# A change to a kernel

A Trainium2 kernel in raw Bass. Each change is traced through the code before it is run; then its result is given, and at the end why.

## The inputs

From the reference program:

~~~python
D_MODEL = 1024
BATCH = 1
SEQ = 256
DEPTH = 1
CHUNK = 64
EPS = 1e-6
LRU_WIDTH = D_MODEL
LRU_HEADS = 8
LRU_HEAD_DIM = LRU_WIDTH // LRU_HEADS
LRU_CONV = 4
LRU_C = 8.0
CONV_WIDTH = D_MODEL
CONV_GROUPS = 8
CONV_K = 3
N_BRANCHES = 2
IN_COLS = 2 * LRU_WIDTH + 3 * CONV_WIDTH + N_BRANCHES * D_MODEL
PEER_HEADS = 8
PEER_NKEYS = 128
PEER_N = PEER_NKEYS * PEER_NKEYS
PEER_DKEY = 256
PEER_HALF = PEER_DKEY // 2
PEER_TOPK = 16
PEER_BLOCK = 128
DEPTH_2 = 2
N_MIXERS = 4
ROPE_THETA = 500000.0
Q_BLOCK = 128
LN_EPS = 1e-5
RMS_EPS = 1e-6
MAX_POS_OFFSET = 4096
DIFF_HEADS = 8
DIFF_HEAD_DIM = 64
FOX_HEADS = 16
FOX_HEAD_DIM = 64
MLA_HEADS = 16
MLA_NOPE = 64
MLA_ROPE = 32
MLA_V = 64
MLA_Q_RANK = 384
MLA_KV_RANK = 256
MOBA_HEADS = 16
MOBA_HEAD_DIM = 64
MOBA_BLOCK = 256
MOBA_TOPK = 3
MOBA_Q_CHUNK = 32
PARTIAL_ROT = 64 // 4
D_FF = 2816
CONV_WIDTH_2 = 3
DEEPNORM_ALPHA = (2 * DEPTH_2) ** 0.25
DEEPNORM_BETA = (8 * DEPTH_2) ** -0.25
_drawn_inputs = setup_inputs
def setup_inputs(seed=0):
    out = dict(first_inputs(seed))
    for name, value in second_inputs(seed + 1).items():
        if name != "x":
            out[name + "_2"] = value
    return out
def setup_inputs(seed=0):
    import zlib
    import numpy as np
    out = dict(_drawn_inputs(seed))
    spreads = {}
    factors = {'b_a': 37.703,
     'b_x': 25.341,
     'diff_lambda_q2_2': 8.0,
     'diff_lambda_k2_2': 8.0,
     'diff_subln_g_2': 86.277,
     'ffn_conv_b_2': 8.0,
     'diff_lambda_q1_2': 64.0,
     'diff_lambda_k1_2': 8.0}
    for name, (base, spread) in spreads.items():
        noise = np.random.default_rng([zlib.crc32(name.encode()), seed]).standard_normal(out[name].shape)
        drawn = base * np.exp(spread * noise) if base else spread * noise
        out[name] = __import__('jax').numpy.asarray(drawn.astype(out[name].dtype))
    for name, factor in factors.items():
        out[name] = (out[name] * factor).astype(out[name].dtype)
    return out
~~~

## The kernel

This version passes the check below. Parts that the changes do not touch are left out, as marked.

~~~python
import math
from contextlib import ExitStack
import numpy as np
import concourse.bass as bass
from concourse import mybir
F32 = mybir.dt.float32
F32R = mybir.dt.float32r
I32 = mybir.dt.int32
U32 = mybir.dt.uint32
ALU = mybir.AluOpType
ACT = mybir.ActivationFunctionType
AX = mybir.AxisListType
SEQ, D = 256, 1024
PARTS = 128
TB = SEQ // PARTS
KC = D // PARTS
# ... lines 17 to 19 left out
HEADS, NKEYS, TOPK = 8, 128, 16
# ... lines 21 to 26 left out
GELU_C, GELU_A = math.sqrt(2.0 / math.pi), 0.044715
TWO_PI_PARTS = (6.28125, 0.0019350051879882812, 3.019916050561733e-07)
ROUND = 1.5 * 2.0 ** 23
G1, CA, CAB, BA, BX, LAM, CB, G2, SP4, NSP4, HBA, HBX = 0, 1, 5, 6, 7, 8, 9, 12, 13, 14, 15, 16
# ... lines 31 to 36 stand in the diff
        self.eng, self.sem, self.base, self.n = eng, sem, 0, 0
        self.it, self.per = None, 0
    def enter(self, it, per, rounds_before=0):
        self.it, self.per = it, per
# ... lines 41 to 44 left out
        self.base, self.n, self.it = self.start + rounds * self.per, 0, None
    def step(self, ins):
        ins.then_inc(self.sem, 1)
        self.n += 1
        return ins
    def wait(self):
        if self.it is None:
            self.eng.wait_ge(self.sem, self.base + self.n)
        else:
            self.eng.wait_ge(self.sem, (self.it - self.first) * self.per + (self.base + self.n))
# ... lines 55 to 61 stand in the diff
RING = 4
def start_of(phase):
    count = 0
    for name, n in STREAM:
# ... lines 66 to 69 left out
class Piece:
    def __init__(self, phase, k, it=0, per=0):
        assert per % RING == 0 or isinstance(it, int)
        self.n = (start_of(phase) if phase else 0) + k
        self.it, self.per = it, per
        if isinstance(it, int):
            self.n, self.it, self.per = self.n + it * per, 0, 0
    @property
    def slot(self):
        return self.n % RING
    @property
    def before(self):
        return self.n // RING if isinstance(self.it, int) else self.it * (self.per // RING) + self.n // RING
    @property
    def count(self):
        return self.n // RING + 1 if isinstance(self.it, int) else self.it * (self.per // RING) + (self.n // RING + 1)
    @property
    def loads(self):
        return 16 * self.count if isinstance(self.it, int) else self.it * (16 * self.per // RING) + 16 * (self.n // RING + 1)
    def later(self, k):
        p = Piece(None, 0)
        p.n, p.it, p.per = self.n + k, self.it, self.per
        return p
# ... lines 93 to 99 stand in the diff
    return Piece(f"ffn{l}", 3 * n if n else 1, it, 12)
def piece_out(l, n, it=0):
    return Piece(f"ffn{l}", 3 * n + 4 if n < FF_CHUNKS - 1 else 3 * n + 2, it, 12)
def build(nc, x, w_mix, w_gate, w_out, w_query, keys, u_tab, v_tab, diff_qk, diff_v, diff_out,
          fox_qk, fox_v, fox_f, fox_out, mask_in, ffn_in, ffn_out, consts_in, params_in, ffn_params_in,
          rows_in, subln_in, lambdas_in, forget_bias_in, positions_in, h_saved, out):
    ctx = ExitStack()
    with ctx:
        def sb(name, shape, dt=F32):
            return ctx.enter_context(nc.sbuf_tensor(name, shape, dt))
        def sem(name):
            return ctx.enter_context(nc.semaphore(name))
# ... lines 112 to 115 left out
        xh = sb("xh", [PARTS, KC * SEQ], F32R)
        xl = sb("xl", [PARTS, KC * SEQ], F32R)
        yh = sb("yh", [PARTS, 2 * SEQ], F32R)
        yl = sb("yl", [PARTS, 2 * SEQ], F32R)
# ... lines 120 to 124 left out
        arena = sb("arena", [PARTS, ARENA])
        ps = ctx.enter_context(nc.psum_tensor("ps", [PARTS, 8 * HALF], F32))
        def bank(b, lo=0, n=HALF):
            return ps[:, b * HALF + lo:b * HALF + lo + n]
        def cols(t, p, lo=0, n=D):
            return t[:, p.slot * D + lo:p.slot * D + lo + n]
        def part(lo, n):
            return arena[:, lo:lo + n]
        def at(t, start, n):
# ... lines 134 to 139 stand in the diff
        perm = consts[:, PERM:PERM + PARTS]
        iota = consts[:, IOTA:IOTA + PARTS]
        freq = consts[:, FREQ:FREQ + 1]
# ... lines 143 to 145 left out
        coef = [h_tok[:, SEQ * n:SEQ * n + SEQ] for n in range(2)]
# ... lines 147 to 149 left out
        mask = part(23040, 512)
        ones256 = part(23552, SEQ)
        ones = part(23552, PARTS)
        rope = part(23808, 2 * SEQ)
        h_back = part(24320, TB * D)
# ... lines 155 to 175 left out
        posu = part(7552, 64).bitcast(U32)
        digit = part(7616, 64).bitcast(U32)
        digitf = part(7680, 64)
# ... lines 179 to 184 stand in the diff
        qk = [part(8192 + 512 * n, 512) for n in range(2)]
        qkr = [part(9216 + 512 * n, 512) for n in range(2)]
        rot = part(10240, 512)
# ... lines 188 to 207 left out
        slot_loaded, slot_high, slot_low, slot_done = (
            [sem(f"slot_{what}{s}") for s in range(RING)] for what in ("loaded", "high", "low", "done"))
        x_loaded, consts_loaded, small_loaded = sem("x_loaded"), sem("consts_loaded"), sem("small_loaded")
        keys_loaded, rows_loaded, pos_loaded = sem("keys_loaded"), sem("rows_loaded"), sem("pos_loaded")
        stored, bias_loaded, mask_loaded = sem("stored"), sem("bias_loaded"), sem("mask_loaded")
        h_kept, h_back_loaded = sem("h_kept"), sem("h_back_loaded")
        turned_high, xc_high, merged_high, coef_high = (
            sem(n) for n in ("turned_high", "xc_high", "merged_high", "coef_high"))
        xc_low, merged_low, coef_low = (sem(n) for n in ("xc_low", "merged_low", "coef_low"))
        dve_steps, act_steps = sem("dve_steps"), sem("act_steps")
        pool_ready = sem("pool_ready")
        h_ready, sumsq_ready, var_ready, rstd_ready = (sem(n) for n in ("h_ready", "sumsq_ready", "var_ready", "rstd_ready"))
        normed, turned, xT_ready = sem("normed"), sem("turned"), sem("xT_ready")
        lam_neg, lam_exp, params_ready = sem("lam_neg"), sem("lam_exp"), sem("params_ready")
        pst_ready, xc_ready, vb_ready, cv_done = (sem(n) for n in ("pst_ready", "xc_ready", "vb_ready", "cv_done"))
        bb_used, sq_ready, inner_ready, tg_ready = (sem(n) for n in ("bb_used", "sq_ready", "inner_ready", "tg_ready"))
        ga_used, tm_ready, tm_used, ri_ready = (sem(n) for n in ("ga_used", "tm_ready", "tm_used", "ri_ready"))
        tt_ready, decay_ready, m_ready, root_ready = (sem(n) for n in ("tt_ready", "decay_ready", "m_ready", "root_ready"))
        merged_ready = sem("merged_ready")
        q_ready, score_done, sc_ready, sc_used = (sem(n) for n in ("q_ready", "score_done", "sc_ready", "sc_used"))
        shifted_ready, exp_ready, sel_ready, sel_turned, chosen_ready = (
# ... lines 229 to 234 stand in the diff
        for kind in ("diff", "fox"):
            att_sems.append({n: sem(f"{kind}_{n}") for n in (
                "v_ready", "qk_ready", "rotated", "rope_done", "scores_done", "max_ready", "probs_ready",
                "mixed_ready", "turned", "turned_ready", "pv_done", "osq_ready", "ovar_ready",
                "orstd_ready", "o_ready", "masked")})
        fz_ready, fexp_ready, bias_ready = (sem(n) for n in ("fz_ready", "fexp_ready", "bias_ready"))
        ffn_sems = [{n: sem(f"ffn{l}_{n}") for n in ("conv_ready", "silu_ready", "hid_ready", "hid_high", "hid_low")} for l in range(2)]
        block = ctx.enter_context(nc.Block())
        def rounds(eng, n, body):
            body(0)
            with eng.Fori(1, n) as it:
                body(it)
        def opening(it):
            return isinstance(it, int) and it == 0
        def following(it, e):
            return (it, 1) if e == 0 else (it + 1, 0)
        def all_pairs(eng, body, n=4, chain=None, steps=0, last_steps=0):
            body(0, 0)
            body(0, 1)
            with eng.Fori(1, n - 1) as it:
# ... lines 255 to 257 left out
                body(it, 1)
            if chain:
                chain.leave(n - 2)
# ... lines 261 to 270 stand in the diff
            with eng.Fori(0, 4) as it:
                if chain:
                    chain.enter(it, 4 * steps)
                for n in range(1, 5):
                    step(n, it)
            if chain:
                chain.leave(4)
            for n in range(17, FF_CHUNKS):
                step(n, 0)
        @block.sync
        def _(sp):
            def load(p, src, n=D):
                if not (isinstance(p.before, int) and p.before == 0):
                    sp.wait_ge(slot_low[p.slot], p.before)
                sp.dma_start(cols(raw, p, 0, n), src).then_inc(slot_loaded[p.slot], 16)
            def pick(t, i):
                return t[i] if isinstance(i, int) else t[bass.ds(i, 1)].rearrange("o p n -> (o p) n")
            def mix_round(c):
                for g in range(MIX_GROUPS):
                    load(Piece("mix", g, c, 8), pick(w_mix[g], c))
                load(Piece("mix", 7, c, 8), pick(w_gate, c), 2 * PARTS)
            rounds(sp, KC, mix_round)
# ... lines 293 to 317 stand in the diff
                if kind == "fox":
                    load(Piece("fox_f", 0), fox_f)
                with sp.Fori(0, 4) as it:
                    for n in range(4):
                        load(Piece(f"{kind}_qk", n, it, 4), pick(qk_src, it * 4 + n))
                for k in range(KC):
                    load(Piece(f"{kind}_out", k), out_src[k])
            def ffn_weights(l):
                def step(n, it):
                    if n < FF_CHUNKS - 1:
                        load(piece_gate(l, n + 1, it), pick(ffn_in[l], it * 8 + (2 * n + 2)))
                        load(piece_up(l, n + 1, it), pick(ffn_in[l], it * 8 + (2 * n + 3)))
                    load(piece_out(l, n, it), pick(ffn_out[l], it * 4 + n))
                load(piece_gate(l, 0), ffn_in[l][0])
                load(piece_up(l, 0), ffn_in[l][1])
                ffn_steps(sp, step)
# ... lines 334 to 337 left out
            for b in range(TB):
                sp.wait_ge(normed, 6 * TB + b + 1)
                sp.dma_start(out[:, b, :], h_tok[:, b * D:(b + 1) * D]).then_inc(stored, 16)
            sp.wait_ge(stored, 16 * TB)
        @block.gpsimd
        def _(pool):
# ... lines 344 to 353 left out
            with pool.Fori(0, HEADS) as it:
# ... lines 355 to 358 left out
        def _(a):
# ... lines 360 to 364 left out
            a.dma_start(subln[:, :], subln_in.partition_broadcast(PARTS)).then_inc(small_loaded, 16)
            a.dma_start(lambdas, lambdas_in.partition_broadcast(PARTS)).then_inc(small_loaded, 16)
            def load_rows(first, n):
                for r in range(n):
                    a.dma_start(rows[:, r * D:(r + 1) * D], rows_in[first + r:first + r + 1, :].partition_broadcast(PARTS)
# ... lines 370 to 377 left out
            def take_high(p, n=D):
# ... lines 379 to 381 left out
                a.activation(cols(high, p, 0, n), cols(raw, p, 0, n), ACT.Copy).then_inc(slot_high[p.slot], 1)
# ... lines 383 to 385 left out
            def evacuate_turned(k, gain=None):
                for n in range(4):
                    a.wait_ge(turned, 4 * k + n + 1)
                    if gain is None:
                        ins = a.activation(turned_part(xh, n), bank(n).rearrange("p (c t) -> p c t", c=4), ACT.Copy)
                    else:
                        for i in range(4):
                            c = 4 * (n % 2) + i
                            ins = a.activation(turned_part(xh, n)[:, i], bank(n, i * PARTS, PARTS), ACT.Copy,
# ... lines 395 to 399 left out
            for n in range(RING):
                take_high(Piece("mix", n))
# ... lines 402 to 410 left out
            def mix_round(c):
                later = not isinstance(c, int)
                piece = [Piece("mix", g, c, 8) for g in range(8)]
# ... lines 414 to 418 left out
                a.activation(vb_sb, bank(1, 0, SEQ), ACT.Copy).then_inc(vb_ready, 1)
# ... lines 420 to 422 left out
                a.activation(chunk_of(yh, 0), xc, ACT.Copy).then_inc(xc_high, 1)
# ... lines 424 to 437 left out
                if later:
                    a.wait_ge(merged_ready, c)
# ... lines 440 to 446 left out
            for c in range(KC):
                if c == KC - 1:
                    take_root(KC)
                a.wait_ge(merged_ready, c + 1)
                a.activation(chunk_of(xh, c), part(M_OUT + c * SEQ, SEQ), ACT.Copy).then_inc(merged_high, 1)
            for c in range(KC):
# ... lines 453 to 458 stand in the diff
                    a.wait_ge(slot_done[p.slot], p.count)
                    if it >= 1:
                        a.wait_ge(score_done, it)
                    a.activation(qs[:, q * SEQ:(q + 1) * SEQ], bank(4 + q, 0, SEQ), ACT.Copy).then_inc(q_ready, 1)
                    if 4 * it + q < 15:
                        ahead(p)
                a.wait_ge(score_done, it + 1)
                if it >= 2:
                    a.wait_ge(sc_used, it - 1)
# ... lines 468 to 485 stand in the diff
                if not first:
# ... lines 487 to 504 stand in the diff
            gelu_block(1, first=True)
            take_high(piece_v(0))
            coef_high_part(0, first=True)
# ... lines 508 to 514 stand in the diff
            sum_squares(2, False)
            evacuate_turned(2)
            load_rows(1, 2)
            a.wait_ge(angle_ready, 1)
            a.activation(rope, angles, ACT.Sin).then_inc(rope_ready, 1)
            def attention(kind, s):
                for k in range(KC):
                    ahead(Piece(f"{kind}_v", k))
                for b in range(4):
                    ins = a.activation(v_tok[:, b * HALF:(b + 1) * HALF], bank(b), ACT.Copy)
# ... lines 525 to 529 left out
                def qk_out(it, e):
                    k_piece = Piece(f"{kind}_qk", 2 * e + 1, it, 4)
                    a.wait_ge(slot_done[k_piece.slot], k_piece.count)
                    if not opening(it):
                        a.wait_ge(s["rope_done" if kind == "diff" else "scores_done"], it * 2 + (e - 1))
                    a.activation(qk[e], bank(4), ACT.Copy).then_inc(s["qk_ready"], 1)
                def pair(it, e, last=False):
# ... lines 537 to 547 left out
                    if kind == "diff":
                        a.activation(pT[:, 0:384], bank(6, 0, 384), ACT.Copy).then_inc(s["turned_ready"], 1)
# ... lines 550 to 553 left out
                    else:
                        for m in range(2):
                            ins = a.activation(pT[:, m * 384:m * 384 + 384], bank(5 + m, 0, 384), ACT.Copy)
# ... lines 557 to 563 left out
            def ffn(l):
                s = ffn_sems[l]
                def hidden(n, it=0, first=False):
# ... lines 567 to 574 left out
                    a.activation(chunk_of(yh, n % 2), hid[n % 2], ACT.Copy).then_inc(s["hid_high"], 1)
                def step(n, it):
                    if n + 1 < FF_CHUNKS:
                        hidden(n + 1, it, first=(opening(it) and n == 0))
                    ahead(piece_out(l, n, it))
                hidden(0, first=True)
                ffn_steps(a, step)
# ... lines 582 to 598 left out
        def _(pe):
# ... lines 600 to 608 left out
            def products(dst, left, right, start, stop):
                pe.matmul(dst, left[1], right[0], start=start, stop=False)
                pe.matmul(dst, left[0], right[1], start=False, stop=False)
                return pe.matmul(dst, left[0], right[0], start=False, stop=stop)
            def project_in(p, dst):
                pe.wait_ge(slot_low[p.slot], p.count)
                for k in range(KC):
                    ins = products(dst, (cols(high, p, k * PARTS, PARTS), cols(low, p, k * PARTS, PARTS)),
                                   (chunk_of(xh, k), chunk_of(xl, k)), k == 0, k == KC - 1)
# ... lines 618 to 631 left out
            pe.wait_ge(xT_ready, 4)
            def mix_round(c):
# ... lines 634 to 637 left out
                for g, (dst, free) in enumerate(dsts):
                    if later and free is not None:
                        pe.wait_ge(free, c)
                    project_in(Piece("mix", g, c, 8), dst)
                gate = Piece("mix", 7, c, 8)
# ... lines 643 to 646 left out
                for n in range(2):
                    ins = products(bank(5, n * SEQ, SEQ), (cols(high, gate, n * PARTS, PARTS), cols(low, gate, n * PARTS, PARTS)),
                                   (chunk_of(yh, 0), chunk_of(yl, 0)), True, True)
                ins.then_inc(slot_done[gate.slot], 1)
            rounds(pe, KC, mix_round)
            for k in range(KC):
                pe.wait_ge(merged_low, k + 1)
                project_out(Piece("mix_out", k), xh, xl, k, k == 0, k == KC - 1)
# ... lines 655 to 664 stand in the diff
                for q in range(4):
                    pe.wait_ge(q_ready, 4 * it + q + 1)
                    for t in range(TB):
                        ins = pe.matmul(bank(2 * (it % 2) + t, q * PARTS, PARTS),
# ... lines 669 to 677 stand in the diff
                for t in range(TB):
                    ins = pe.transpose(bank(n // 2, (n % 2) * SEQ + t * PARTS, PARTS),
                                       sel[:, n * SEQ + t * PARTS:n * SEQ + (t + 1) * PARTS], ident)
                if n != 0:
                    ins.then_inc(sel_turned, 1)
            def scatter_round(it):
# ... lines 684 to 690 stand in the diff
                    ins.then_inc(scat_done, 1)
            rounds(pe, SEQ // 16, scatter_round)
            def expert_step(j, it):
# ... lines 694 to 705 stand in the diff
                pe.wait_ge(xT_ready, 4 * k_turn)
                for k in range(KC):
                    project_out(Piece(f"{kind}_v", k), xh, xl, k, k == 0, k == KC - 1)
# ... lines 709 to 715 left out
                def pair(it, e, last=False):
# ... lines 717 to 719 left out
                    if not opening(it):
# ... lines 721 to 725 left out
                    for m in range(2):
                        for t in range(TB):
                            dst = bank(2 * e + m, t * SEQ, SEQ)
                            if kind == "fox":
                                pe.matmul(dst, ones, at(bias_rows, it * 4 * SEQ + (2 * e + m) * SEQ, SEQ),
                                          start=True, stop=False)
                            ins = pe.matmul(dst, src[64 * m:64 * m + 64, t * PARTS:(t + 1) * PARTS],
# ... lines 733 to 738 left out
                    if kind == "diff":
# ... lines 740 to 742 left out
                        for n, (t, k) in enumerate(((0, 0), (1, 0), (1, 1))):
                            ins = pe.transpose(bank(6, n * PARTS, PARTS), att[:, t * SEQ + k * PARTS:t * SEQ + (k + 1) * PARTS], ident)
                        ins.then_inc(s["turned"], 1)
                    else:
                        pe.wait_ge(s["probs_ready"], n1)
                        for m in range(2):
                            for n, (t, k) in enumerate(((0, 0), (1, 0), (1, 1))):
# ... lines 750 to 753 left out
                    if not (opening(it) and e == 0):
                        pe.wait_ge(s["o_ready"], it * 2 + e)
                    if kind == "diff":
                        for t, terms in enumerate((((0, 0),), ((1, 0), (2, 1)))):
                            for n, k in terms:
                                ins = pe.matmul(bank(7, t * PARTS, PARTS), pT[:, n * PARTS:(n + 1) * PARTS],
                                                at(v_tok, it * 2 * PARTS + (k * D + e * PARTS), PARTS),
                                                start=(n < 2), stop=(n != 1))
                    else:
                        for m in range(2):
                            for t, terms in enumerate((((0, 0),), ((1, 0), (2, 1)))):
                                for n, k in terms:
                                    ins = pe.matmul(bank(7, (2 * m + t) * 64, 64), pT[:, m * 384 + n * PARTS:m * 384 + (n + 1) * PARTS],
                                                    at(v_tok, it * 4 * 64 + (k * D + (2 * e + m) * 64), 64),
# ... lines 768 to 776 left out
                pe.wait_ge(xT_ready, 4 * k_turn + 4)
                for k in range(KC):
                    project_out(Piece(f"{kind}_out", k), xh, xl, k, k == 0, k == KC - 1)
            def ffn(l, k_turn):
                s = ffn_sems[l]
                turn(k_turn, h_tok, 3 + 2 * l)
                pe.wait_ge(xT_ready, 4 * k_turn + 4)
# ... lines 784 to 786 left out
                def step(n, it):
                    if n + 1 < FF_CHUNKS:
                        if not (opening(it) and n == 0):
                            pe.wait_ge(s["hid_ready"], it * 4 + n)
                        gate_and_up(n + 1, it)
                    pe.wait_ge(s["hid_low"], it * 4 + (n + 1))
                    project_out(piece_out(l, n, it), chunk_of(yh, n % 2), chunk_of(yl, n % 2), 0,
                                first=(opening(it) and n == 0), last=(n == FF_CHUNKS - 1))
                gate_and_up(0)
                ffn_steps(pe, step)
# ... lines 797 to 802 left out
        def _(v):
# ... lines 804 to 812 left out
            def low_of(dst, src, src_high):
                return v.tensor_tensor(dst, src, src_high.bitcast(F32), ALU.subtract)
            def evacuate_turned(k, gain=None):
                for n in range(4):
                    v.wait_ge(turned_high, 4 * k + n + 1)
                    if gain is None:
                        ins = low_of(turned_part(xl, n), bank(n).rearrange("p (c t) -> p c t", c=4), turned_part(xh, n))
                    else:
                        for i in range(4):
                            c = 4 * (n % 2) + i
                            ins = v.scalar_tensor_tensor(out=turned_part(xl, n)[:, i], in0=bank(n, i * PARTS, PARTS),
                                                         scalar=params[:, c * NP + gain:c * NP + gain + 1],
                                                         in1=turned_part(xh, n)[:, i].bitcast(F32), op0=ALU.mult, op1=ALU.subtract)
                    ins.then_inc(xT_ready, 1)
# ... lines 827 to 837 left out
            def variance(k, b, eps):
                v.wait_ge(sumsq_ready, TB * k + b + 1)
                v.tensor_scalar(var[:, b:b + 1], sumsq[:, b:b + 1], 1.0 / D, eps, ALU.mult, ALU.add).then_inc(var_ready, 1)
# ... lines 841 to 848 left out
            def layer_norm(k, last):
# ... lines 850 to 860 left out
                for b in range(TB):
                    h = tile(h_tok, b)
                    v.wait_ge(rstd_ready, TB * k + b + 1)
                    chain.step(v.tensor_scalar(h, h, negmean[:, b:b + 1], rstd[:, b:b + 1], ALU.add, ALU.mult))
# ... lines 865 to 869 left out
                    v.tensor_tensor(h, h, rows[:, D:], ALU.add).then_inc(normed, 1)
# ... lines 871 to 873 left out
            for n in range(RING):
                take_low(Piece("mix", n))
# ... lines 876 to 884 left out
            v.tensor_reduce(lam2, pairs, AX.X, ALU.add).then_inc(lamdot_ready, 1)
# ... lines 886 to 888 left out
            link(v.tensor_tensor(small[2], small[2], small[1], ALU.add))
# ... lines 890 to 895 left out
            link(v.tensor_scalar(nlam, nlam, -LAMBDA_INIT, None, ALU.add))
            link(v.tensor_scalar(subln[:, :], subln[:, :], 1.0 - LAMBDA_INIT, None, ALU.mult))
            def finish(c, n):
# ... lines 899 to 901 left out
                link(v.tensor_tensor_scan(msq, decay, ix, 0.0, ALU.mult, ALU.add))
                link(v.tensor_tensor(gate_a, gate_a, msq, ALU.mult))
                v.scalar_tensor_tensor(out=at(arena, c, SEQ), in0=gate_a, scalar=0.5, in1=gate_b,
                                       op0=ALU.mult, op1=ALU.add).then_inc(merged_ready, 1)
            def mix_round(c):
# ... lines 907 to 909 left out
                v.tensor_copy(pst, at(params, c * NP, NP)).then_inc(pst_ready, 1)
                v.wait_ge(pst_ready, c + 1)
                piece = [Piece("mix", g, c, 8) for g in range(8)]
                v.wait_ge(slot_done[0], piece[0].count)
                xa = bank(0, 0, SEQ)
                link(v.tensor_scalar(xc, xa, pst[:, CA + 3:CA + 4], pst[:, CAB:CAB + 1], ALU.mult, ALU.add))
                for k in (1, 2, 3):
                    ins = v.scalar_tensor_tensor(out=xc[:, k:], in0=xa[:, :SEQ - k], scalar=pst[:, CA + 3 - k:CA + 4 - k],
                                                 in1=xc[:, k:], op0=ALU.mult, op1=ALU.add)
# ... lines 919 to 924 left out
                low_of(chunk_of(yl, 0), xc, chunk_of(yh, 0)).then_inc(xc_low, 1)
# ... lines 926 to 931 left out
                for k in (1, 2):
                    link(v.scalar_tensor_tensor(out=yb[:, k:], in0=cv[:, :SEQ - k], scalar=pst[:, CB + 2 - k:CB + 3 - k],
                                                in1=yb[:, k:], op0=ALU.mult, op1=ALU.add))
# ... lines 935 to 940 left out
                link(v.tensor_scalar(inner, sq, GELU_A, 1.0, ALU.mult, ALU.add))
# ... lines 942 to 944 left out
                v.scalar_tensor_tensor(out=gg, in0=tg, scalar=1.0, in1=ga, op0=ALU.add, op1=ALU.mult).then_inc(ga_used, 1)
# ... lines 946 to 949 left out
                v.scalar_tensor_tensor(out=gate_a, in0=tm[:, 0:SEQ], scalar=1.0, in1=gg,
                                       op0=ALU.add, op1=ALU.mult)
                v.scalar_tensor_tensor(out=gate_b, in0=tm[:, SEQ:], scalar=1.0, in1=ybb,
                                       op0=ALU.add, op1=ALU.mult).then_inc(tm_used, 1)
                ahead(piece[7])
                v.wait_ge(ri_ready, c + 1)
                v.scalar_tensor_tensor(out=ix, in0=ti, scalar=1.0, in1=xc,
                                       op0=ALU.add, op1=ALU.mult)
                v.wait_ge(tt_ready, c + 1)
                link(v.tensor_scalar(t1, tt, 2.0, 2.0, ALU.mult, ALU.add))
# ... lines 960 to 962 left out
            with v.Fori(1, KC) as it:
# ... lines 964 to 966 left out
            def merged_low_part(c):
                v.wait_ge(merged_high, c + 1)
                low_of(chunk_of(xl, c), part(M_OUT + c * SEQ, SEQ), chunk_of(xh, c)).then_inc(merged_low, 1)
# ... lines 970 to 973 left out
            for c in range(KC):
                ahead(Piece("mix_out", c))
            last = Piece("mix_out", KC - 1)
            v.wait_ge(slot_done[last.slot], last.count)
            for b in range(TB):
                for n in (2 * b, 2 * b + 1):
                    h = h_tok[:, n * HALF:(n + 1) * HALF]
                    ins = v.scalar_tensor_tensor(out=h, in0=bank(n), scalar=0.5, in1=h, op0=ALU.mult, op1=ALU.add)
# ... lines 982 to 987 stand in the diff
                v.wait_ge(sc_ready, it + 1)
                for q in range(4 * it, min(4 * it + 4, 15)):
                    ahead(Piece("query", q))
# ... lines 991 to 1010 left out
                chain.step(ins)
                c4 = cand.rearrange("p (m a b) -> p m a b", m=4, a=16)
                t4 = top1.rearrange("p (m h k) -> p m h k", m=4, h=2)
                v.tensor_tensor(c4, t4[:, :, 0, :].unsqueeze(3).to_broadcast([PARTS, 4, 16, 16]),
                                t4[:, :, 1, :].unsqueeze(2).to_broadcast([PARTS, 4, 16, 16]), ALU.add)
# ... lines 1016 to 1044 left out
                for n, (by, op) in enumerate(((4, ALU.logical_shift_right), (15, ALU.bitwise_and))):
# ... lines 1046 to 1053 left out
                    for b in range(TB):
                        ins = v.tensor_reduce(chosen_of(1 + n)[:, b], e4[:, 2 * b:2 * b + 2], AX.X, ALU.add)
                    chain.step(ins)
            v.wait_ge(exp_ready, 1)
            w3 = sel[:, 0:SEQ].rearrange("p (g k) -> p g k", k=16)
            s16 = expsum[:, 0:16]
            link(v.tensor_reduce(s16, w3, AX.X, ALU.add))
            link(v.reciprocal(s16, s16))
            chain.wait()
            v.tensor_tensor(w3, w3, s16.unsqueeze(2).to_broadcast([PARTS, 16, 16]), ALU.mult).then_inc(sel_ready, 1)
            v.wait_ge(chosen_ready, 2)
# ... lines 1065 to 1070 stand in the diff
                        v.wait_ge(scat_done, it * 4 + (g - 1))
                    v.tensor_tensor(one_hot[g % 2].rearrange("p (t i) -> p t i", t=4),
                                    at(sel_i, it * 16 + 4 * g, 4).unsqueeze(2).to_broadcast([PARTS, 4, PARTS]),
                                    iota4, ALU.is_equal)
                    for u in range(4):
                        ins = v.tensor_scalar(one_hot_w[g % 2][:, u * PARTS:(u + 1) * PARTS], iota,
# ... lines 1077 to 1098 stand in the diff
            coef_low_part(0)
# ... lines 1100 to 1106 stand in the diff
                for n in (2 * b, 2 * b + 1):
                    cs = slice(n * HALF, (n + 1) * HALF)
                    ins = v.tensor_tensor(h_tok[:, cs], h_back[:, cs], bank(n), ALU.add)
                ins.then_inc(h_ready, 1)
# ... lines 1111 to 1119 left out
            v.wait_ge(pos_loaded, 16)
            v.wait_ge(consts_loaded, 16)
            ang, flip = angles[:, SEQ:], angles[:, 0:SEQ]
            link(v.tensor_copy(ang, rope[:, 0:SEQ].bitcast(I32)))
            link(v.tensor_scalar(ang, ang, freq, None, ALU.mult))
            link(v.tensor_scalar(turns, ang, 1.0 / (2.0 * math.pi), ROUND, ALU.mult, ALU.add))
            link(v.tensor_scalar(turns, turns, -ROUND, None, ALU.add))
            for c in TWO_PI_PARTS:
                link(v.scalar_tensor_tensor(out=ang, in0=turns, scalar=-c, in1=ang, op0=ALU.mult, op1=ALU.add))
            link(v.tensor_scalar(ang, ang, 3.1415925, -3.1415925, ALU.min, ALU.max))
            link(v.scalar_tensor_tensor(out=flip, in0=ang, scalar=-1.0, in1=ang, op0=ALU.mult, op1=ALU.max))
            v.tensor_scalar(flip, flip, -1.0, math.pi / 2.0, ALU.mult, ALU.add).then_inc(angle_ready, 1)
            rope2 = [rope[:, n * SEQ:(n + 1) * SEQ].unsqueeze(1).to_broadcast([PARTS, 2, SEQ]) for n in range(2)]
            def attention(kind, s):
                for k in range(KC):
                    ahead(Piece(f"{kind}_v", k))
                if kind == "diff":
                    v.wait_ge(mask_loaded, 16)
                if kind == "fox":
# ... lines 1139 to 1144 left out
                    link(v.tensor_scalar(fz, bank(7, 0, SEQ)[0:16, :], fbias[0:16, :], None, ALU.add))
# ... lines 1146 to 1150 left out
                    link(v.tensor_tensor_scan(c16, ones256[0:16, :], fz, 0.0, ALU.mult, ALU.add))
# ... lines 1152 to 1156 left out
                def rotary(it, e):
                    v.wait_ge(s["rotated"], it * 2 + (e + 1))
                    if not opening(it):
# ... lines 1160 to 1163 left out
                    v.tensor_tensor(qkr[e], qkr[e], rot, ALU.add).then_inc(s["rope_done"], 1)
                def pair(it, e, last=False):
                    n1 = it * 2 + (e + 1)
                    v.wait_ge(s["scores_done"], n1)
                    for m in range(2):
                        ins = v.tensor_tensor(sm[:, m * HALF:(m + 1) * HALF], bank(2 * e + m), mask, ALU.add)
# ... lines 1170 to 1174 left out
                    if kind == "diff":
# ... lines 1176 to 1182 left out
                        for t in range(TB):
                            a_t = att[:, t * SEQ:(t + 1) * SEQ]
                            ins = v.scalar_tensor_tensor(out=a_t, in0=pr[:, HALF + t * SEQ:HALF + (t + 1) * SEQ],
                                                         scalar=rl2[:, t:t + 1], in1=a_t, op0=ALU.mult, op1=ALU.add)
# ... lines 1187 to 1190 left out
                        v.tensor_scalar(ovar, osq, 1.0 / PARTS, EPS_RMS, ALU.mult, ALU.add).then_inc(s["ovar_ready"], 1)
                        v.wait_ge(s["orstd_ready"], n1)
                        for t in range(TB):
                            ins = v.scalar_tensor_tensor(out=at(o_tok, it * 2 * PARTS + (t * D + e * PARTS), PARTS),
# ... lines 1195 to 1197 left out
                    else:
# ... lines 1199 to 1201 left out
                        for m in range(2):
                            for t in range(TB):
                                ins = v.tensor_scalar(at(o_tok, it * 4 * 64 + (t * D + (2 * e + m) * 64), 64),
# ... lines 1205 to 1211 left out
            def ffn(l):
                s = ffn_sems[l]
                def hidden(n, it=0):
# ... lines 1215 to 1217 left out
                    link(v.tensor_copy(p, at(ffn_params, it * 16 + (l * FF_CHUNKS + n) * 4, 4)))
                    v.wait_ge(slot_done[piece_gate(l, n, it).slot], piece_gate(l, n, it).count)
                    link(v.tensor_scalar(conv[e], gate, p[:, 2:3], p[:, 3:4], ALU.mult, ALU.add))
                    for k in (1, 2):
                        ins = v.scalar_tensor_tensor(out=conv[e][:, k:], in0=gate[:, :SEQ - k], scalar=p[:, 2 - k:3 - k],
                                                     in1=conv[e][:, k:], op0=ALU.mult, op1=ALU.add)
# ... lines 1224 to 1232 left out
                    low_of(chunk_of(yl, e), hid[e], chunk_of(yh, e)).then_inc(s["hid_low"], 1)
                def step(n, it):
                    if n + 1 < FF_CHUNKS:
                        hidden(n + 1, it)
                    ahead(piece_out(l, n, it))
# ... lines 1238 to 1280 left out
def kernel(**inputs):
# ... lines 1282 to 1334 left out
    h_saved = nc.dram_tensor("h_saved", (PARTS, TB * D), F32, kind="Internal").ap()
# ... lines 1336 to 1339 left out
~~~

## The check

Each version is built for the chip and then run in the instruction-level simulator with its race detector on. The run must end, and the outputs must be finite and agree with the reference within bounds. A version can fail by a data race, a semaphore race, a deadlock, NaN or inf, wrong values, a read of memory that it has not written, or a refusal by the build. The simulator fills memory that was never written with NaN and refuses most reads of bytes that still belong to an earlier tile.

## Change 1, to the kernel above

~~~diff
--- before.py
+++ after.py
@@ -31,6 +31,9 @@
 NP = 17
 IDENT, PERM, IOTA, FREQ, HSEL = 0, 128, 256, 384, 385
 NCONST = 401
+EARLY_OF_ROUND = (4, 4, 4, 8)
+EARLY = sum(EARLY_OF_ROUND)
+LATE = NKEYS - EARLY
 ARENA = 32768
 class Chain:
     def __init__(self, eng, sem):
@@ -55,7 +58,7 @@
     def link(self, ins):
         self.step(ins)
         self.wait()
-STREAM = [("mix", 8 * KC), ("mix_out", KC), ("query", 16), ("expert", 256),
+STREAM = [("mix", 8 * KC), ("mix_out", KC), ("query", 16), ("expert", NKEYS + LATE),
           ("diff_v", KC), ("diff_qk", 16), ("diff_out", KC), ("ffn0", 3 * FF_CHUNKS),
           ("fox_v", KC), ("fox_f", 1), ("fox_qk", 16), ("fox_out", KC), ("ffn1", 3 * FF_CHUNKS)]
 TOTAL = sum(n for _, n in STREAM)
@@ -93,7 +96,7 @@
 def piece_u(j, it=0):
     return Piece("expert", j if j < 3 else 2 * j - 2, it, 8)
 def piece_v(j, it=0):
-    return Piece("expert", 2 * j + 3 if j < NKEYS - 2 else j + NKEYS, it, 8)
+    return Piece("expert", 2 * j + 3, it, 8) if j < LATE - 3 else Piece("expert", j + LATE, it, 4)
 def piece_gate(l, n, it=0):
     return Piece(f"ffn{l}", 3 * n - 1 if n else 0, it, 12)
 def piece_up(l, n, it=0):
@@ -134,6 +137,12 @@
             return t[:, bass.ds(start, n)]
         def chunk_of(t, k):
             return t[:, k * SEQ:(k + 1) * SEQ]
+        def weights_of(token, j, j_end):
+            return arena[:, :].rearrange("p (j t) -> p j t", t=SEQ)[:, j:j_end, bass.ds(token, 4)].rearrange("p j t -> p t j")
+        def coefficients(j, it):
+            return coef[j % 2] if j < LATE else at(arena, it * (4 * SEQ) + j * SEQ, SEQ)
+        def scattered(g):
+            return bank(g).rearrange("p (t j) -> p t j", t=4)
         def turned_part(t, n):
             return t[:, :].rearrange("p (c t) -> p c t", c=KC)[:, 4 * (n % 2):4 * (n % 2) + 4, n // 2 * PARTS:(n // 2 + 1) * PARTS]
         ident = consts[:, IDENT:IDENT + PARTS]
@@ -179,6 +188,8 @@
         best = part(7744, 64)
         sel = part(7808, 3 * SEQ)
         expsum = part(8576, 32)
+        early_u = [part(9216 + D * n, D) for n in range(4)]
+        xf = part(13312, KC * SEQ)
         v_tok = part(0, TB * D)
         bias_rows = part(2048, 16 * SEQ)
         o_tok = part(6144, TB * D)
@@ -229,6 +240,9 @@
             sem(n) for n in ("shifted_ready", "exp_ready", "sel_ready", "sel_turned", "chosen_ready"))
         one_hots_ready, scat_done, w_written = sem("one_hots_ready"), sem("scat_done"), sem("w_written")
         gelu_ready, coef_ready = sem("gelu_ready"), sem("coef_ready")
+        xf_ready, early_done, early_gelu, early_weighed = (
+            sem(n) for n in ("xf_ready", "early_done", "early_gelu", "early_weighed"))
+        early_loaded = [sem(f"early_loaded{n}") for n in range(4)]
         angle_ready, rope_ready, lamdot_ready, lamexp_ready = (
             sem(n) for n in ("angle_ready", "rope_ready", "lamdot_ready", "lamexp_ready"))
         att_sems = []
@@ -261,10 +275,15 @@
             body(n - 1, 0)
             body(n - 1, 1, last=True)
         def expert_steps(eng, step):
-            with eng.Fori(0, 31) as it:
+            step(0, 0)
+            with eng.Fori(0, (LATE - 4) // 4) as it:
                 for j in range(1, 5):
                     step(j, it)
-            for j in range(NKEYS - 3, NKEYS):
+            step(LATE - 3, 0)
+            with eng.Fori(0, EARLY // 4) as it:
+                for j in range(LATE - 2, LATE + 2):
+                    step(j, it)
+            for j in range(NKEYS - 2, NKEYS):
                 step(j, 0)
         def ffn_steps(eng, step, chain=None, steps=0):
             step(0, 0)
@@ -293,25 +312,35 @@
             sp.dma_start(keysT, keys).then_inc(keys_loaded, 16)
             for k in range(KC):
                 load(Piece("mix_out", k), w_out[k])
-            for q in range(16):
-                if q == 4:
+            p = 0
+            for it, early in enumerate(EARLY_OF_ROUND):
+                for q in range(4 * it, 4 * it + 4):
+                    load(Piece("query", q), w_query[q])
+                if it == 3:
+                    for j in range(3):
+                        load(piece_u(j), u_tab[j])
+                if it == 0:
+                    sp.wait_ge(merged_ready, KC)
+                for p in range(p, p + early):
+                    if p >= 4:
+                        sp.wait_ge(early_done, p - 3)
+                    sp.dma_start(early_u[p % 4], u_tab[LATE + p]).then_inc(early_loaded[p % 4], 16)
+                p += 1
+                if it == 0:
                     sp.wait_ge(h_ready, TB)
                     sp.dma_start(h_saved, h_tok[:, :]).then_inc(h_kept, 16)
-                load(Piece("query", q), w_query[q])
-            for j in range(3):
-                load(piece_u(j), u_tab[j])
             sp.wait_ge(one_hots_ready, SEQ // 4)
             def expert_step(j, it):
+                if j == NKEYS - 2:
+                    sp.wait_ge(coef_low, LATE)
+                    sp.wait_ge(h_kept, 16)
+                    sp.dma_start(h_back, h_saved).then_inc(h_back_loaded, 16)
+                    sp.dma_start(rope[:, 0:SEQ].bitcast(I32), positions_in.partition_broadcast(PARTS)).then_inc(pos_loaded, 16)
+                    sp.dma_start(mask, mask_in).then_inc(mask_loaded, 16)
                 load(piece_v(j, it), pick(v_tab, it * 4 + j))
-                if j < NKEYS - 3:
+                if j < LATE - 3:
                     load(piece_u(j + 3, it), pick(u_tab, it * 4 + (j + 3)))
-            expert_step(0, 0)
             expert_steps(sp, expert_step)
-            sp.wait_ge(coef_ready, 120)
-            sp.wait_ge(h_kept, 16)
-            sp.dma_start(h_back, h_saved).then_inc(h_back_loaded, 16)
-            sp.dma_start(rope[:, 0:SEQ].bitcast(I32), positions_in.partition_broadcast(PARTS)).then_inc(pos_loaded, 16)
-            sp.dma_start(mask, mask_in).then_inc(mask_loaded, 16)
             def attention_weights(kind, v_src, qk_src, out_src):
                 for k in range(KC):
                     load(Piece(f"{kind}_v", k), v_src[k])
@@ -453,6 +482,7 @@
                 ahead(Piece("mix_out", c))
             sum_squares(1, False)
             evacuate_turned(1, G2)
+            early = 0
             for it in range(4):
                 for q in range(4):
                     p = Piece("query", 4 * it + q)
@@ -468,18 +498,21 @@
                 for b in range(TB):
                     ins = a.activation(sc[it % 2][:, b * HALF:(b + 1) * HALF], bank(2 * (it % 2) + b), ACT.Copy)
                 ins.then_inc(sc_ready, 1)
+                for early in range(early, early + EARLY_OF_ROUND[it]):
+                    a.wait_ge(early_done, early + 1)
+                    a.activation(part((LATE + early) * SEQ, SEQ), bank(4 + early % 4, 0, SEQ), ACT.Gelu_apprx_tanh
+                                 ).then_inc(early_gelu, 1)
+                early += 1
             a.wait_ge(shifted_ready, 1)
             a.activation(sel[:, 0:SEQ], sel[:, 0:SEQ], ACT.Exp).then_inc(exp_ready, 1)
             for b in range(2):
                 a.wait_ge(sel_turned, b + 1)
                 n = (2 - b) * SEQ
                 a.activation(chosen[:, b * HALF:b * HALF + n], bank(b, 0, n), ACT.Copy).then_inc(chosen_ready, 1)
-            w3 = arena[:, :].rearrange("p (j t) -> p j t", t=SEQ)
             with a.Fori(0, SEQ // 16) as it:
                 for g in range(4):
-                    dst = w3[:, :, bass.ds(it * 16 + 4 * g, 4)].rearrange("p j t -> p t j")
                     a.wait_ge(scat_done, it * 4 + (g + 1))
-                    a.activation(dst, bank(g).rearrange("p (t j) -> p t j", t=4), ACT.Copy).then_inc(w_written, 1)
+                    a.activation(weights_of(it * 16 + 4 * g, 0, LATE), scattered(g)[:, :, 0:LATE], ACT.Copy).then_inc(w_written, 1)
             def gelu_block(j, it=0, first=False):
                 p = piece_u(j, it)
                 a.wait_ge(slot_done[p.slot], p.count)
@@ -487,18 +520,19 @@
                     a.wait_ge(coef_low, it * 4 + (j - 1))
                 a.activation(coef[j % 2], bank(4 + j % 4, 0, SEQ), ACT.Gelu_apprx_tanh).then_inc(gelu_ready, 1)
             def coef_high_part(j, it=0, first=False):
-                a.wait_ge(coef_ready, it * 4 + (j + 1))
+                if j < LATE:
+                    a.wait_ge(coef_ready, it * 4 + (j + 1))
                 if not first:
                     p = piece_v(j - 2, it)
                     a.wait_ge(slot_done[p.slot], p.count)
-                a.activation(chunk_of(yh, j % 2), coef[j % 2], ACT.Copy).then_inc(coef_high, 1)
+                a.activation(chunk_of(yh, j % 2), coefficients(j, it), ACT.Copy).then_inc(coef_high, 1)
             def expert_step(j, it):
-                if j + 2 < NKEYS:
+                if j + 2 < LATE:
                     gelu_block(j + 2, it)
                 ahead(piece_v(j, it))
                 if j + 2 < NKEYS:
                     coef_high_part(j + 2, it)
-                if j + 3 < NKEYS:
+                if j + 3 < LATE:
                     ahead(piece_u(j + 3, it))
             a.wait_ge(scat_done, SEQ // 4)
             gelu_block(0, first=True)
@@ -508,7 +542,6 @@
             coef_high_part(1, first=True)
             for j in range(3):
                 ahead(piece_u(j))
-            expert_step(0, 0)
             expert_steps(a, expert_step)
             load_rows(0, 1)
             a.dma_start(fbias[0:16, :], forget_bias_in).then_inc(bias_loaded, 16)
@@ -655,10 +688,11 @@
             turn(1, tmp, 1)
             pe.wait_ge(xT_ready, 8)
             pe.wait_ge(keys_loaded, 16)
+            early = 0
             for it in range(4):
                 for q in range(4):
                     if it >= 1:
-                        pe.wait_ge(q_ready, 4 * (it - 1) + q + 1)
+                        pe.wait_ge(early_gelu, early - 4 + q + 1)
                     project_in(Piece("query", 4 * it + q), bank(4 + q, 0, SEQ))
                 if it >= 2:
                     pe.wait_ge(sc_ready, it - 1)
@@ -669,9 +703,20 @@
                                         qs[:, q * SEQ + t * PARTS:q * SEQ + (t + 1) * PARTS],
                                         keysT[:, (4 * it + q) * PARTS:(4 * it + q + 1) * PARTS], start=True, stop=True)
                 ins.then_inc(score_done, 1)
+                if it == 0:
+                    pe.wait_ge(xf_ready, 1)
+                for early in range(early, early + EARLY_OF_ROUND[it]):
+                    pe.wait_ge(early_loaded[early % 4], 16 * (early // 4 + 1))
+                    if early >= 4:
+                        pe.wait_ge(early_gelu, early - 3)
+                    for k in range(KC):
+                        ins = pe.matmul(bank(4 + early % 4, 0, SEQ), early_u[early % 4][:, k * PARTS:(k + 1) * PARTS],
+                                        chunk_of(xf, k), start=(k == 0), stop=(k == KC - 1))
+                    ins.then_inc(early_done, 1)
+                early += 1
             for j in range(3):
                 if j == 0:
-                    pe.wait_ge(q_ready, 16)
+                    pe.wait_ge(early_gelu, EARLY)
                 project_in(piece_u(j), bank(4 + j, 0, SEQ))
             pe.wait_ge(sel_ready, 1)
             for n in range(3):
@@ -684,7 +729,7 @@
                 for g in range(4):
                     pe.wait_ge(one_hots_ready, it * 4 + (g + 1))
                     if not opening(it):
-                        pe.wait_ge(w_written, it * 4 + (g - 3))
+                        pe.wait_ge(early_weighed, it * 4 + (g - 3))
                     for u in range(4):
                         ins = pe.matmul(bank(g, u * PARTS, PARTS), one_hot[g % 2][:, u * PARTS:(u + 1) * PARTS],
                                         one_hot_w[g % 2][:, u * PARTS:(u + 1) * PARTS], start=True, stop=True)
@@ -694,12 +739,11 @@
                 pe.wait_ge(coef_low, it * 4 + (j + 1))
                 project_out(piece_v(j, it), chunk_of(yh, j % 2), chunk_of(yl, j % 2), 0,
                             first=(opening(it) and j == 0), last=(j == NKEYS - 1))
-                if j + 3 < NKEYS:
+                if j + 3 < LATE:
                     if not (opening(it) and j == 0):
                         pe.wait_ge(gelu_ready, it * 4 + j)
                     project_in(piece_u(j + 3, it), bank(4 + (j + 3) % 4, 0, SEQ))
-            pe.wait_ge(w_written, SEQ // 4)
-            expert_step(0, 0)
+            pe.wait_ge(early_weighed, SEQ // 4)
             expert_steps(pe, expert_step)
             turn(2, h_tok, 2)
             def attention(kind, s, k_turn):
@@ -982,6 +1026,8 @@
                 ins.then_inc(h_ready, 1)
             rms(1)
             evacuate_turned(1, G2)
+            v.wait_ge(xT_ready, 8)
+            v.tensor_tensor(xf, xh[:, :].bitcast(F32), xl[:, :].bitcast(F32), ALU.add).then_inc(xf_ready, 1)
             top4 = top1.rearrange("p (b q k) -> p b q k", b=TB, q=4)
             idx4 = idxf.rearrange("p (b q k) -> p b q k", b=TB, q=4)
             for it in range(4):
@@ -1065,6 +1111,10 @@
             v.wait_ge(h_kept, 16)
             weight, sel_i, sel_j = (chosen[:, n * SEQ:(n + 1) * SEQ] for n in range(3))
             iota4 = iota.unsqueeze(1).to_broadcast([PARTS, 4, PARTS])
+            def weigh_early(n, token, g):
+                v.wait_ge(w_written, n)
+                w = weights_of(token, LATE, NKEYS)
+                v.tensor_tensor(w, w, scattered(g)[:, :, LATE:], ALU.mult).then_inc(early_weighed, 1)
             def one_hot_round(it):
                 for g in range(4):
                     if not (opening(it) and g < 2):
@@ -1077,22 +1127,24 @@
                                               at(sel_j, it * 16 + (4 * g + u), 1), at(weight, it * 16 + (4 * g + u), 1),
                                               ALU.is_equal, ALU.mult)
                     ins.then_inc(one_hots_ready, 1)
+                    if not (opening(it) and g == 0):
+                        weigh_early(it * 4 + g, it * 16 + (4 * g - 4), (g - 1) % 4)
             rounds(v, SEQ // 16, one_hot_round)
+            weigh_early(SEQ // 4, SEQ - 4, 3)
             def weigh(j, it=0):
                 v.wait_ge(gelu_ready, it * 4 + (j + 1))
                 v.tensor_tensor(coef[j % 2], coef[j % 2], at(arena, it * 4 * SEQ + j * SEQ, SEQ), ALU.mult).then_inc(coef_ready, 1)
             def coef_low_part(j, it=0):
                 v.wait_ge(coef_high, it * 4 + (j + 1))
-                low_of(chunk_of(yl, j % 2), coef[j % 2], chunk_of(yh, j % 2)).then_inc(coef_low, 1)
+                low_of(chunk_of(yl, j % 2), coefficients(j, it), chunk_of(yh, j % 2)).then_inc(coef_low, 1)
             def expert_step(j, it):
-                if j + 2 < NKEYS:
+                if j + 2 < LATE:
                     weigh(j + 2, it)
                 ahead(piece_v(j, it))
                 if j + 2 < NKEYS:
                     coef_low_part(j + 2, it)
-                if j + 3 < NKEYS:
+                if j + 3 < LATE:
                     ahead(piece_u(j + 3, it))
-            v.wait_ge(w_written, SEQ // 4)
             weigh(0)
             weigh(1)
             take_low(piece_v(0))
@@ -1100,7 +1152,6 @@
             coef_low_part(1)
             for j in range(3):
                 ahead(piece_u(j))
-            expert_step(0, 0)
             expert_steps(v, expert_step)
             v.wait_ge(h_back_loaded, 16)
             for b in range(TB):
~~~

### Trace

1. Hunks in order.
 - Constants: EARLY = 4+4+4+8 = 20, LATE = 108.
 - STREAM gives "expert" 128+108 = 236 pieces; `piece_v` changes its formula at j = 105.
 - Helpers `weights_of`, `coefficients`, `scattered`. Arena: `early_u` 9216..13312, `xf` 13312..15360.
 - Semaphores: three early counts, `xf_ready`, four `early_loaded`.
 - `expert_steps` is re-cut. SP interleaves early loads with query loads and moves the `h_back` load.
 - ACT: early gelus on banks 4..7 into blocks 108..127; copies only blocks 0..107 from the scatter.
 - PE: early matmuls, changed waits. DVE: `xf`, `weigh_early`, dropped `w_written` wait.

2. Does the stream stay gapless? u(j) = 2j-2, so u(107) = 212. v(104) = 2·104+3 = 211; v(105) = 105+108 = 213; v(127) = 235. SP loads v(104), u(107), v(105), then v only, since `if j < LATE - 3` admits j up to 104. That is 0..235 exactly once. 236 is a multiple of 4, and start_of("expert") = 64+8+16 = 88, so later phases keep their slot alignment (diff_v starts at 324).

3. Loop cut: step(0); trips 0..25 with j = 1..4 reach 4·25+4 = 104; step(105); trips 0..4 with j = 106..109 reach 125; then 126, 127. In the first loop the base j is under 105, so v uses per 8; in the second, per 4. With per 4, `it * (self.per // RING)` advances one round per trip and the slot is fixed by the base. Slot 2 at j = 106: n = 88+214 = 302, count 76+it. Correct. Base tests such as `j + 2 < LATE` are false for all j ≥ 106 and true throughout the first loop; step(105) still makes block 107. They agree with the real j.

4. SP counters: `for p in range(p, p + early)` gives 0..3, then `p += 1` gives 4; then 4..7, 8..11, 12..19. PE and ACT use the same idiom with `early`. u_tab rows 108..127 are each loaded once. Slot reuse: p = 4 waits early_done 1, p = 19 waits 16, which is tile 15 finished. Each `early_loaded[n]` has one DMA in flight and PE waits 16·(early//4+1), the full count the Trainium skill's DMA page demands.

5. Does a cycle form in the query rounds? If `ahead` handles the piece one ring later (its body is left out), ACT round 0 needs query 4. SP reaches that after tiles 0..3, which wait only for merged_ready KC, and after h_ready TB, both from before the rounds. Round 1 needs query 8; SP first loads tiles 4..7, waiting early_done 1..4, which PE issues in round 0. Round 2 needs query 12; SP first needs early_done 5..8 from PE round 1. Round 3 needs u0..u2 from ACT's `ahead`; SP loads them before tiles 12..19 (`if it == 3`), and their slots need only query 12..14 low-taken in DVE round 2. Tile 16 waits early_done 13; PE tile 16 waits early_gelu 13; ACT gives that after early_done 13. Every wait points backwards.

6. Banks 4..7. Query q in round 1 waits early_gelu 4-4+q+1 = q+1, the gelu of tile q on bank 4+q. Round 3: early = 12, waits 9+q, tile 8+q. Right. Could an early matmul overwrite a query not yet copied? PE has waited `q_ready, 4 * it + q + 1` for all four q to make the scores. Tiles 16..19 wait 13..16. The u blocks 0..2 wait early_gelu 20, and bank 7 for u(3) last held tile 19. No open collision.

7. Operands: `xf`, `early_u` are fp32 SBUF with 128-column stationaries and 256 output columns, half a bank. `xf` follows `v.wait_ge(xT_ready, 8)`, so all of xl is complete, and xh was awaited by turned_high. PE waits xf_ready. Product u·(xh+xl) matches the split product.

8. What lived in 9216..15360 and 27648..32768 before? M_OUT, `tmp`, `keysT`, `qs` and `sc` are placed in left-out lines. Mixer scratch is over by `sp.wait_ge(merged_ready, KC)`. The merged blocks are still read afterwards, but query 0..3 loads before the tiles wait for slot_low of mix_out 4..7. The printed DVE order puts `ahead(Piece("mix_out", c))` after the definition of `merged_low_part`; its calls are left out. The visible query scratch, posu to expsum, ends at 8608. The rest cannot be placed here.

9. Scatter. ACT writes blocks 0..107, over tiles and `xf`, only after scat_done; PE finished its early matmuls before that. DVE `weigh_early(it*4+g, it*16+4g-4, (g-1)%4)`: it=0, g=1 gives n=1, token 0, bank 0; it=5, g=0 gives n=20, token 76, bank 3, and group 19 covers tokens 76..79. The tail is (64, 252, 3). All 64 groups are covered, bounds 0..255. `at` already passes plain integers to `bass.ds`.

10. PE reuses bank g at early_weighed it*4+g-3: it=1, g=0 waits 1, group 0. `w_written` precedes each weighing, so ACT and DVE never read one bank together, nor does PE write beneath them. DVE takes only one PSUM input and writes SBUF. Cycle? Group k on PE needs weighing k-4, issued after one-hot k-3; none needs a later one-hot.

11. Who orders the gelu writes before `weigh_early`? PE waited early_gelu 20 before scattering, scat_done reaches ACT, w_written reaches DVE. Ordered through semaphores.

12. Late steps. `coef_high_part(108)` skips coef_ready, a suspicious omission. It waits slot_done of v(106), and PE's first project_out follows `pe.wait_ge(early_weighed, SEQ // 4)`, so the products are complete. Address: at(arena, it·1024+j·256), j = 108..111, it = 0..4, ends at block 127. DVE's low part waits coef_high j+1. yh reuse: v(j-2), correct parity.

13. Removed `v.wait_ge(w_written, SEQ // 4)`: the tail weigh_early waits 64. Removed PE w_written: early_weighed 64 implies it.

14. `h_back` load at step 126 waits coef_low 108, so weigh(107) is done. Its targets span 23040..26368, blocks 90..103; the early products start at 27648. v126 is not needed for coef_low 108, so SP cannot block itself.

15. Weighing: slots, counts, banks and cycles close. The riskiest new access is ACT's unguarded read of weighed blocks 108..127, closed by PE's early_weighed 64 wait through slot_done. What remains is unseen arena placement. The forecast is a pass.

Verdict before the run: it passes the check (chance of passing: 82 in 100).

### Result

The version passed the check.

## Why change 1 passed

A near version deadlocked:

~~~text
DeadlockException: Deadlock detected!
simulate(): machine quiescent with 32 timeline(s) still parked — deadlock:
  Core 0: ACT waits for SP, SP waits for PE, PE waits for ACT.
  The program has branches, so an instruction said to be still to come may never run.
  Core 0: ACT is stuck at I-1199 (EventSemaphore, just before kernel.py:410): slot_loaded0 (Sem100) is 352 and must be >= 368. SP I-212 (DMACopy, kernel.py:304) wou
~~~

From that version to this one:

~~~diff
--- before.py
+++ after.py
@@ -317,4 +317,7 @@
                 for q in range(4 * it, 4 * it + 4):
                     load(Piece("query", q), w_query[q])
+                if it == 3:
+                    for j in range(3):
+                        load(piece_u(j), u_tab[j])
                 if it == 0:
                     sp.wait_ge(merged_ready, KC)
@@ -327,6 +330,4 @@
                     sp.wait_ge(h_ready, TB)
                     sp.dma_start(h_saved, h_tok[:, :]).then_inc(h_kept, 16)
-            for j in range(3):
-                load(piece_u(j), u_tab[j])
             sp.wait_ge(one_hots_ready, SEQ // 4)
             def expert_step(j, it):
~~~

The place that could most easily have broken is the fourth query round, where SP feeds both the shared slot ring and the early tiles. SP issues in order, so a `wait_ge` on a tile holds back every later load.

In the passing version `if it == 3:` loads `piece_u(0..2)` before tiles 12 to 19. Their slots are those of queries 12 to 14, released by DVE's `ahead` in round 2, so SP gets past them.

The near version put these loads after all tiles. The message shows the cost: ACT waits for `slot_loaded0` to go from 352 to 368. `piece_u(0)` is stream piece 88, slot 0, and `loads` is 16·(88//4+1) = 368, so the missing increment is its load.

The message names the cycle, ACT on SP, SP on PE and PE on ACT, but as printed it gives only ACT's semaphore; the other two waits are read from the code. ACT's `ahead(p)` after query 12 stalls, so `q_ready` stays at 13. PE waits for 14 before the scores of query 13, so tile 12 is never computed. SP at tile 16 waits for `early_done` 13, and the loads behind it never issue.

The rule comes from the code: a load on SP's queue that another engine needs before it can release SP's wait must be issued ahead of that wait.

On a chip. No chip run of this version is shown, and a pass in the simulator leaves that open.

The trace in hindsight. The forecast was right. Step 5 decided it: it placed u0..u2 ahead of tiles 12 to 19 and found their slots released in round 2, which is the break in the near version's cycle. One step has a false number. Step 14 says "blocks 90..103"; 23040 to 26368 covers blocks 90 to 102, since 26368 is block 103's first word. The early products still start at 27648, so its finding stands. Step 5 rested on the left-out body of `ahead`; the wait for 368 in the message fits its reading of one ring later. Step 8 left the arena placement open; the pass settles it for the simulated run only.

To carry over. When loads on one queue are interleaved with waits for another engine's progress, check that each load the waited-on engine needs, directly or through a third engine, is issued before the wait. Count the lookahead: here `ahead` on query 12 already needs the first piece of the next phase.
